# A change to a kernel

A Trainium2 kernel in raw Bass. Each change is traced through the code before it is run; then its result is given, and at the end why.

## The inputs

From the reference program:

~~~python
D_MODEL = 2048
BATCH = 1
SEQ = 256
DEPTH = 1
CHUNK = 64
Q_BLOCK = 128
HEAD_DIM = 128
D_MIX = D_MODEL
D_SB = D_MIX // 2
D_CH = D_MIX - D_SB
N_HEADS_SB = D_SB // HEAD_DIM
N_HEADS_CH = D_CH // HEAD_DIM
LEFT_CHUNKS = 8
BAND = LEFT_CHUNKS + 1
REL_CLIP = 256
N_REL = REL_CLIP + CHUNK
D_IN = 4 * D_SB + 4 * D_CH
NORM_EPS = 1e-6
NEG_BIG = -1e30
MLA_NOPE = 128
MLA_ROPE = 64
MLA_V = 128
MLA_HEADS = D_MODEL // MLA_V
MLA_Q_RANK = 768
MLA_KV_RANK = 512
MLA_QK = MLA_NOPE + MLA_ROPE
ROPE_THETA = 10000.0
SWA_HEAD_DIM = 64
SWA_HEADS = D_MODEL // SWA_HEAD_DIM
SWA_KV_HEADS = 4
SWA_GROUP = SWA_HEADS // SWA_KV_HEADS
WINDOW = 128
BLOCK = 128
REL_BUCKETS = 32
REL_MAX_DIST = 128
D_FF = 5632
CONV_WIDTH = 3
EPS = 1e-6
NEG = -1e30
MLA_IN = MLA_Q_RANK + MLA_KV_RANK + MLA_ROPE
SWA_Q = SWA_HEADS * SWA_HEAD_DIM
SWA_KV = SWA_KV_HEADS * SWA_HEAD_DIM
N_BRANCH = 2
IN_COLS = MLA_IN + SWA_Q + 2 * SWA_KV + N_BRANCH * D_MODEL
_drawn_inputs = setup_inputs
def setup_inputs(seed=0):
    out = dict(first_inputs(seed))
    for name, value in second_inputs(seed + 1).items():
        if name != "x":
            out[name + "_2"] = value
    return out
def setup_inputs(seed=0):
    import zlib
    import numpy as np
    out = dict(_drawn_inputs(seed))
    spreads = {}
    factors = {'norm_g': 6.122,
     'q_norm_g': 8.0,
     'k_norm_g': 8.0,
     'rel_bias': 8.0,
     'g_q_lat_2': 50.392,
     'g_kv_lat_2': 23.096,
     'sinks_2': 56.128,
     'conv_b_2': 200.0,
     'c_2': 3.509,
     'w_ada_2': 3.298,
     'b_ada_2': 8.0,
     'g_pre_mix_2': 8.0,
     'g_post_mix_2': 8.0,
     'w_in_2': 4.818,
     'w_uq_2': 5.144,
     'w_ukv_2': 4.839,
     'rel_bias_2': 44.38,
     'w_o_2': 4.82,
     'g_pre_ffn_2': 8.0,
     'g_post_ffn_2': 8.0,
     'w_up_2': 4.689,
     'conv_w_2': 4.679,
     'w_down_2': 4.686}
    for name, (base, spread) in spreads.items():
        noise = np.random.default_rng([zlib.crc32(name.encode()), seed]).standard_normal(out[name].shape)
        drawn = base * np.exp(spread * noise) if base else spread * noise
        out[name] = __import__('jax').numpy.asarray(drawn.astype(out[name].dtype))
    for name, factor in factors.items():
        out[name] = (out[name] * factor).astype(out[name].dtype)
    return out
~~~

## The kernel

This version passes the check below. Parts that the changes do not touch are left out, as marked.

~~~python
from contextlib import ExitStack, contextmanager
import numpy as np
import concourse.bass as bass
from concourse import mybir
F32 = mybir.dt.float32
F32R = mybir.dt.float32r
BF16 = mybir.dt.bfloat16
ALU = mybir.AluOpType
ACT = mybir.ActivationFunctionType
AX = mybir.AxisListType
ds = bass.ds
P = 128
SEQ = 256
ST = SEQ // P
D = 2048
KT = D // P
PANEL = 512
SLOTS = KT // 2
AHEAD = 3
RING = 4
EPS = 1e-6
NEG = -1e30
HD = 128
N_A = N_B = 8
CHUNK = 64
REL_CLIP = 256
N_REL = REL_CLIP + CHUNK
MLA_H, ROPE, Q_RANK, KV_RANK = 16, 64, 768, 512
QT, VT = Q_RANK // P, KV_RANK // P
LAT = Q_RANK + KV_RANK + ROPE
SWA_H, SWA_G, SWA_D, WINDOW, BUCKETS = 32, 4, 64, 128, 32
BAND = 2 * WINDOW
FF = 5632
FT = FF // P
TOEP = 384
C_NORM, C_PREMIX, C_POSTMIX, C_PREFFN, C_POSTFFN, C_C, C_QLAT, C_KVLAT, C_QN, C_KN = (
    0, 32, 48, 64, 80, 16, 96, 102, 106, 107)
C_ADA, C_CONVB, C_CONVW = 128, 256, 384
PARAM_ROWS = [108, 96, FT * 2, FT * 2, FT * 2, FT * 2]
SH1, SC1, GT1, SH2, SC2, GT2 = range(6)
class Tally:
    def __init__(self, eng, credits):
        self.eng, self.credits = eng, credits
# ... lines 44 to 47 left out
        if self.i is not None and key in self.stride:
# ... lines 49 to 52 left out
    def ready(self, sem, k=1):
        return self._next(("ready", sem.name), k) + self.credits.get(sem.name, 0)
    def free(self, sem, k=1):
        return self._next(("free", sem.name), k)
    def skip(self, sem, k=1, what="ready"):
        self._next((what, sem.name), k)
    @contextmanager
    def loop(self, n, **strides):
        keys = {}
        for name, k in strides.items():
            what, sem = name.split("_", 1)
            keys[(what, sem)] = k
        before = dict(self.count)
        with self.eng.Fori(0, n) as i:
            self.i, self.stride = i, keys
            yield i
            self.i = None
        for key in {*self.count, *keys}:
            moved = self.count.get(key, 0) - before.get(key, 0)
            if moved != keys.get(key, 0):
                raise ValueError(f"{key}: moved {moved}, stride {keys.get(key, 0)}")
            self.count[key] = before.get(key, 0) + n * moved
def block_kernel(nc, x, norm_g, w_in, q_norm_g, k_norm_g, rel_bias, w_out, c_2, w_ada_2, b_ada_2,
# ... lines 76 to 79 left out
    with ctx:
# ... lines 81 to 83 left out
        credits = {"chunk_used": RING, "acc_free0": 1, "acc_free1": 1,
                   "ada_done": 2, "qk_transposed": 1, "qkT_full": 1, "scores_done": 1, "s_read": 1,
                   "p_transposed": 1, "pT_full": 1, "o_ready": 1, "o_done": 1,
                   "bias_used": 2, "gates_used": 1, "conv_sum": 4, "y_done": 2,
                   "sb_w_done": 2, "sb_o_ready": 1, "sb_o_done": 1, "sb_transposed": 1, "sb_qkT": 1,
                   "sb_zdone": 1, "sb_cum": 1}
        def sem(name):
            s = ctx.enter_context(nc.semaphore(name))
            semaphores[name] = s
            return s
# ... lines 94 to 100 left out
        ada_raw = sb("ada_raw", [P, 2, 1024])
        arena = sb("arena", [P, 19584])
        def rows(at, width):
            return arena[:, at:at + ST * width].rearrange("p (s n) -> p s n", s=ST)
        X = rows(0, D)
        QKV_B = rows(0, 3 * N_B * HD)
        QKV_A = rows(6144, 3 * N_A * HD)
        ADA_1 = arena[:, 12288:12288 + 2 * D]
        ADA_SC2 = arena[:, 16384:16384 + D]
        PARAM = arena[:, 16384:16384 + 768].rearrange("p (t n) -> p t n", t=6)
# ... lines 111 to 120 left out
        G_MIX = arena[:, 8192:8192 + D]
        G_FFN = arena[:, 4096:4096 + D]
# ... lines 123 to 132 stand in the diff
        pT = sb("pT", [P, 2, 384])
# ... lines 134 to 139 left out
        ident = sb("ident", [P, P])
# ... lines 141 to 145 left out
        ones = sb("ones", [P, P])
        col = sb("col", [P, 6 * P])
        mod = sb("mod", [P, 6, KT])
# ... lines 149 to 157 left out
        GATES = (rows(18432, PANEL), rows(12288, PANEL))
# ... lines 159 to 163 left out
        PS = ctx.enter_context(nc.psum_tensor("PS", [P, 8, 512], F32))
# ... lines 165 to 172 stand in the diff
        expanded = pT[0:SWA_H, 1, 0:383]
# ... lines 174 to 182 left out
        win_dram = nc.dram_tensor("window_bias", (SWA_H, TOEP), F32, kind="Internal").ap()
# ... lines 184 to 187 left out
        acc_free = [sem("acc_free0"), sem("acc_free1")]
# ... lines 189 to 191 left out
        ada_done = sem("ada_done")
# ... lines 193 to 204 left out
        act_step, dve_step, pool_step = sem("act_step"), sem("dve_step"), sem("pool_step")
# ... lines 206 to 208 left out
        rows_T = sem("rows_T")
# ... lines 210 to 215 left out
        sums_b_ready, mean_b_ready, inv_b_ready = sem("sums_b_ready"), sem("mean_b_ready"), sem("inv_b_ready")
# ... lines 217 to 223 stand in the diff
        lat_inv = sem("lat_inv")
        q_acc, q_out = sem("q_acc"), sem("q_out")
# ... lines 226 to 232 stand in the diff
        down_done, bank_squared, h_ready, fin_ready = (
            sem("down_done"), sem("bank_squared"), sem("h_ready"), sem("fin_ready"))
        fin_diag, fin_sum, fin_act = sem("fin_diag"), sem("fin_sum"), sem("fin_act")
        def give(eng, *names):
            for name in names:
                eng.nop().then_inc(semaphores[name], credits[name])
# ... lines 239 to 252 left out
        DVE_PANEL = dict(ready_hi_ready=8)
        START_B = (1, 3)
        SKEW = 4
        UNITS = tuple((j, (s,)) for s in range(ST) for j in range(SKEW)) + \
            tuple((j, tuple(range(ST))) for j in range(SKEW, SLOTS))
        GROUPS = tuple((j, tuple(range(ST))) for j in range(SLOTS))
        T_SEAM_2 = 8 + 8
        T_SEAM_4 = T_SEAM_2 + len(UNITS) + 5 + 8
        X_PIECES = ((0, 256), (256, 512), (512, 1024), (1024, 1536), (1536, D))
        COLUMNS = ((0, 1), (2, 3), (4,), (5,), (6,), (7,), (), ())
# ... lines 263 to 269 stand in the diff
            return None if odd or who is None else (*who, j % 4)
# ... lines 271 to 279 stand in the diff
        N_PANELS = 16 + 4 + 3 + 1 + 4 + 4 + 4 + 4
        UQ, N_UQ, N_UKV = 4 * (HD + ROPE), 4 * QT, 4 * VT
        @block.sync
        def _(sp):
# ... lines 284 to 299 left out
            def load_ada(row, c0):
                j = n_ada[0] % 2
                n_ada[0] += 1
                sp.wait_ge(ada_done, T.free(ada_done))
                sp.dma_start(ada_raw[:, j, :], w_ada_2[0, ds(row, P), ds(c0, 1024)]).then_inc(ada_landed[j], 16)
            def panel(w, c0, following, beside=None, width=PANEL, block=lambda j: j):
                for slot in range(SLOTS):
                    if slot + RING < SLOTS:
                        load_chunk(w, block(slot + RING), c0, width=width)
                    else:
                        following(slot + RING - SLOTS)
                    if beside is not None:
                        beside(slot)
            def panels(n, w, c0, following, beside=None, block=lambda j: j, **strides):
                strides = dict(ready_lo_ready=8, **strides)
                if n > 1:
                    with T.loop(n - 1, **strides) as i:
                        panel(w, i * PANEL + c0, lambda j: load_chunk(w, block(j), i * PANEL + (c0 + PANEL)),
                              None if beside is None else lambda slot: beside(i, slot), block=block)
                last = c0 + PANEL * (n - 1)
                panel(w, last, following, None if beside is None else lambda slot: beside(n - 1, slot), block=block)
            def upto(w, c0, block=lambda j: j):
                return lambda j: load_chunk(w, block(j), c0)
# ... lines 323 to 354 left out
            def ada_piece(part, first, slots=(0, 2, 4, 6)):
                def beside(i, slot):
                    if slot in slots:
                        n = first + slots.index(slot)
                        load_ada(i * (len(slots) * P // 2) + n // 2 * P, part * D + 1024 * (n % 2))
                return beside
# ... lines 361 to 386 left out
            for j in range(N_UKV):
                load_ukv(j + RING) if j + RING < N_UKV else load_chunk(W_IN2, j + RING - N_UKV, LAT)
# ... lines 389 to 395 stand in the diff
            def load_down(kt, half):
                load(w_down_2[0, ds(kt * P, P), 1024 * half:1024 * (half + 1)])
            def sh2_beside(p):
                def beside(slot):
                    if slot in O_PIECES[p]:
                        kt, half = late_piece(p, slot)
# ... lines 402 to 428 left out
            for k, (s, b) in enumerate(FINAL_ORDER):
                cols = slice(PANEL * b, PANEL * (b + 1))
                if (s, b) in BY_PE:
                    sp.wait_ge(fin_act, BY_PE.index((s, b)) + 1)
                else:
                    sp.wait_ge(fin_ready, sum(p not in BY_PE for p in FINAL_ORDER[:k + 1]))
                sp.dma_start(out[0, s * P:(s + 1) * P, cols], X[:, s, cols]).then_inc(stored, 16)
            sp.wait_ge(stored, 16 * 4 * ST)
# ... lines 437 to 442 stand in the diff
            nc.gpsimd.memset(ident[:], 0.0).then_inc(pool_step, 1)
            nc.gpsimd.memset(zero_c[:], 0.0).then_inc(pool_step, 1)
            pool.wait_ge(pool_step, 2)
            select(ident[:], ALU.not_equal, 0, 1, -1, 1.0).then_inc(const_ready, 1)
            for dst, v in ((ident_b, 0.0), (tri, -1.0), (below, 1.0), (neg_b, NEG), (ones, 1.0), (minus1, -1.0)):
                nc.gpsimd.memset(dst[:], v).then_inc(pool_step, 1)
# ... lines 449 to 490 left out
            def rope(dst, src, heads, done):
# ... lines 492 to 498 left out
                nc.gpsimd.tensor_tensor(dst[:, :, 0:w], src, cosT[:, :, 0:w], ALU.mult).then_inc(pool_step, 1)
# ... lines 500 to 506 stand in the diff
                    nc.gpsimd.dma_start(dst[:, :, ROPE * e:ROPE * (e + 1)], src.rearrange("(s p) n -> p s n", p=P))\
                        .then_inc(rope_landed, 16)
# ... lines 509 to 514 stand in the diff
            pool.wait_ge(acc_zeroed, 3)
            for e in range(2):
                nc.gpsimd.memset(krT[e][ROPE * (1 - e):ROPE * (2 - e), :], 0.0).then_inc(pool_step, 1)
                pool.wait_ge(pool_step, T.ready(pool_step))
            rope(stage_r, KR[:], 1, pool_step)
            pool.wait_ge(pool_step, T.ready(pool_step))
            nc.gpsimd.tensor_copy(stage_r[:, :, ROPE:2 * ROPE], stage_r[:, :, 0:ROPE]).then_inc(kr_staged, 1)
            pool.wait_ge(kr_ready, 1)
            pool.wait_ge(kv_inv_ready, 1)
# ... lines 524 to 529 stand in the diff
                for j in range(2):
# ... lines 531 to 536 stand in the diff
# ... lines 537 to 541 left out
            pool.wait_ge(acc_free[1], credits["acc_free1"] + 16 + 4 + 4 + 1)
            def window_bias(pair):
                b = pair % 2
                pool.wait_ge(bias_used, T.free(bias_used))
                src = bass.AP(win_dram.tensor, 2 * pair * TOEP, [[1, P], [TOEP, 2], [1, BAND]])
# ... lines 547 to 559 left out
            pool.wait_ge(o_ready, credits["o_ready"] + N_B + MLA_H)
            nc.gpsimd.memset(ADA_SH2[1], 0.0).then_inc(acc_zeroed, 1)
# ... lines 562 to 576 stand in the diff
# ... lines 577 to 790 left out
            def panel(start=None, before=None, func=None, gates=GATES[1], ahead=0, more=0):
                for slot in range(SLOTS):
                    if slot >= ahead:
                        split()
                    if func is not None and slot == (SLOTS - 1 if start else SLOTS - 2):
                        table_for(func)
                    if slot == SLOTS - 1 and func is not None:
                        gate(func, gates, inv_x if func == ACT.Silu else None)
                        for _ in range(more):
                            split()
                        if func == ACT.Silu:
                            nc.scalar.preload_act_table_set("natural_log_exp_and_others")
                    heads(slot, start, before)
# ... lines 804 to 886 left out
            for g in range(4):
                for k in range(QT):
# ... lines 889 to 897 left out
                    if g == 0 and k < 4:
                        part, s = divmod(k, ST)
                        act.wait_ge(acc_free[s], 1 + 16 + 4 + 3)
                        square(LATR[:, s, 0:Q_RANK] if part == 0 else LATR[:, s, Q_RANK:Q_RANK + KV_RANK],
                               squares[:, k:k + 1])
                    if g == 0 and k == 3:
# ... lines 904 to 909 stand in the diff
# ... lines 910 to 997 left out
            def up_panel(before, odd, last=False):
                for slot in range(SLOTS):
# ... lines 1000 to 1002 left out
                    if slot < 2:
                        cross(slot, (0 if odd else B_UP1) + slot)
                    if slot in (4, 5):
# ... lines 1006 to 1015 stand in the diff
            rest_of_first_panel(*seam_4)
            with T.loop(10, **{k: 4 * v for k, v in LANDED.items()}, free_chunk_used=16,
# ... lines 1018 to 1026 left out
                taps(42 + b, b, credits["conv_sum"] + FT + 2)
# ... lines 1028 to 1058 left out
        def _(dve):
# ... lines 1060 to 1067 left out
            def link(ins):
                ins.then_inc(dve_step, 1)
                dve.wait_ge(dve_step, T.ready(dve_step))
# ... lines 1071 to 1102 left out
            def ada(acc, half, kt):
                j = n_ada[0] % 2
                n_ada[0] += 1
                dve.wait_ge(ada_landed[j], T.ready(ada_landed[j], 16))
                part = acc[:, 1024 * half:1024 * (half + 1)]
                dve.wait_ge(ada_done, T.ready(ada_done, 0))
                nc.vector.scalar_tensor_tensor(out=part, in0=ada_raw[:, j, :], scalar=silu_c[:, ds(kt, 1)],
# ... lines 1110 to 1128 stand in the diff
                nc.vector.scalar_tensor_tensor(out=gains[:, j, :], in0=mod[:, part, :], scalar=1.0,
                                               in1=col[:, g:g + KT], op0=ALU.add, op1=ALU.mult).then_inc(mod_ready, 1)
                dve.wait_ge(mod_ready, T.ready(mod_ready))
# ... lines 1132 to 1272 left out
            ADA = dict(ready_ada_landed0=32, ready_ada_landed1=32, ready_ada_done=4)
# ... lines 1274 to 1283 left out
            def ada_piece(acc, p, slot, first, slots=(0, 2, 4, 6)):
                if slot in slots:
                    n = first + slots.index(slot)
                    ada(acc, n % 2, p * (len(slots) // 2) + n // 2)
# ... lines 1288 to 1386 left out
            OUTP = dict(**DP, **ADA)
            def add_out(c0, bank=0, rows=range(ST)):
                dve.wait_ge(x_again, 32)
                for s in rows:
                    products(s)
# ... lines 1392 to 1404 stand in the diff
                split()
                ada_piece(ADA_SC2, 0, slot, OUT_PIECES + 8)
# ... lines 1407 to 1444 left out
            for j in range(N_UQ):
# ... lines 1446 to 1454 left out
                if j == 5:
                    dve.wait_ge(kr_T, 1)
                    for s in range(ST):
# ... lines 1458 to 1464 stand in the diff
                    nc.vector.tensor_copy(kv_inv, PS[:, 3, 0:SEQ]).then_inc(kv_inv_ready, 1)
            T.skip(chunk_used, N_UQ + N_UKV)
            dve.wait_ge(kv_inv_ready, 1)
            for g in range(4):
                for k in range(VT):
                    if k == VT - 1:
                        for a in range(2):
# ... lines 1472 to 1475 left out
                                                               ALU.mult)
# ... lines 1477 to 1484 stand in the diff
            HEADS4 = dict(ready_scores_done=4, free_p_transposed=4, ready_s_read=4, ready_p_done=4, ready_o_ready=4)
            def panel(p, start, before, out, acc=None):
                for slot in range(SLOTS):
                    split()
                    if acc is not None:
                        ada_piece(acc, p, slot, 0)
                    elif slot == SLOTS - 1:
                        out(p)
                    heads(slot, start, before)
                if acc is not None:
# ... lines 1495 to 1501 stand in the diff
                return QN_T[:, ds(p * (4 * SEQ), 4 * SEQ)].rearrange("p (h s n) -> p h s n", h=4, s=ST)[:, :, s, :]
# ... lines 1503 to 1507 left out
                last.then_inc(gates_used, 1)
# ... lines 1509 to 1514 stand in the diff
                panel(i + 1, ("swa", i + 1), ("swa", i), gate_mla, ADA_GT1)
            dve.wait_ge(acc_zeroed, 4)
# ... lines 1517 to 1524 left out
            def gates_panel(p, before=None, last=False):
# ... lines 1526 to 1537 stand in the diff
            nc.vector.nop().then_inc(rows_ready, 2)
            def sh2_piece(p, slot):
                if slot in O_PIECES[p]:
                    kt, half = late_piece(p, slot)
# ... lines 1542 to 1556 stand in the diff
                    gated(s, squares=True)
                    nc.vector.tensor_tensor(MIX[:, s, cols], PS[:, 2 * ((i + 1) % 2) + s, :], G_MIX[:, cols],
                                            ALU.mult).then_inc(acc_free[s], 1)
            def dots(p, rows=range(ST)):
                cols = slice(PANEL * p, PANEL * (p + 1))
                for s in rows:
                    dve.wait_ge(acc_free[s], 1 + N_PANELS - 4 + p + 1)
# ... lines 1564 to 1570 stand in the diff
            for p in range(1, 3):
# ... lines 1572 to 1577 stand in the diff
            for slot in range(SLOTS - AHEAD):
                split()
            def residual(s, *quarters):
                for q in quarters:
                    cols = slice(PANEL * q, PANEL * (q + 1))
# ... lines 1583 to 1609 left out
# ... lines 1610 to 1616 stand in the diff
# ... lines 1617 to 1649 left out
            def up_panel(before, odd, kt=None, last=False):
                for slot in range(SLOTS):
# ... lines 1652 to 1662 left out
                    if slot in (5, 6):
                        product(before + (slot - 5), slot - 5)
# ... lines 1665 to 1671 stand in the diff
                up_panel(i * 4 + 2, False, i * 2 + 1)
            with T.loop(2, **UP) as i:
# ... lines 1674 to 1688 left out
            dve.wait_ge(y_done, credits["y_done"] + FT)
            with T.loop(10, ready_hi_ready=4, ready_y_hi=2) as i:
                for j in range(2):
# ... lines 1692 to 1699 stand in the diff
# ... lines 1700 to 1742 left out
        def _(pe):
# ... lines 1744 to 1752 left out
            def chunk(slot, kts, a_hi=None, a_lo=None, width=PANEL, k0=0, bank=0, wait=True):
                a_hi, a_lo = a_hi or aT_hi, a_lo or aT_lo
                m = n[0] % RING
                n[0] += 1
                pe.wait_ge(lo_ready, T.ready(lo_ready))
                wh = w_hi[:, m, :].rearrange("p (k n) -> p k n", k=2)
                wl = w_lo[:, m, :].rearrange("p (k n) -> p k n", k=2)
                for s in range(ST):
                    if slot == 0 and wait:
                        pe.wait_ge(acc_free[s], T.free(acc_free[s]))
                    for k in range(2):
                        kt = 2 * slot + k
                        mm = three(PS[:, bank + s, 0:width], a_hi[:, k0 + kt, s * P:(s + 1) * P], a_lo[:, k0 + kt, s * P:(s + 1) * P],
                                   wh[:, k, 0:width], wl[:, k, 0:width], kt == 0, kt == kts - 1)
                    if slot == kts // 2 - 1 and s == 0:
                        mm.then_inc(acc_ready, 1)
                mm.then_inc(chunk_used, 1)
# ... lines 1770 to 1788 left out
            def keep_busy(n, bank):
                for _ in range(n):
                    pe.transpose(PS[:, bank, 0:P], ident[:], ident[:])
# ... lines 1792 to 1824 left out
            def turned_panel(src, step):
                base = T.ready(aT_ready, 8) - 8
                for slot in range(SLOTS):
                    pe.wait_ge(aT_ready, base + slot + 1)
                    step(slot, lambda n: pe.wait_ge(aT_ready, base + n))
                    if slot in (2, 3):
# ... lines 1831 to 1851 stand in the diff
                if kind == "mla":
                    for s in range(ST):
                        tr = pe.transpose(PS[:, B_S1, P * s:P * (s + 1)], stage_r[:, s, :], ident[:])
                    tr.then_inc(qk_transposed, 1)
                    return
                for qk in range(1 if kind == "swa" and j else 2):
                    for s in range(ST):
                        tr = pe.transpose(PS[:, B_T, SEQ * qk + P * s:SEQ * qk + P * (s + 1)], stage[:, s, qk, :], ident[:])
# ... lines 1860 to 1971 left out
            pe.wait_ge(o_done, credits["o_done"] + N_B)
            def values(kind, i, j):
# ... lines 1974 to 1984 stand in the diff
                        else:
                            head_O(h[0], values(*h), *((2, SWA_D) if h[0] == "swa" else ()))
                    if h := due(slot, 3, start, before):
                        sb_C(h[2] % 2) if h[0] == "sb" else head_P(h[0])
                    if h := due(slot, 1, start, before):
                        if h[0] == "mla":
                            mla_S(h[1], h[2])
                        else:
                            sb_Z(h[2] % 2) if h[0] == "sb" else head_S(h[0])
                    if h := due(slot, 0, start, before):
                        if h[0] == "sb":
                            sb_T()
                        elif h[0] == "swa" or h[2] % 2 == 0:
                            head_T(h[0], h[2])
# ... lines 1999 to 2002 left out
            turning_panel(gated_heads, credits["gates_used"] + 3)
# ... lines 2004 to 2017 stand in the diff
# ... lines 2018 to 2020 left out
            base = T.ready(aT_ready, len(UNITS)) - len(UNITS)
# ... lines 2022 to 2077 left out
            for g in range(4):
                for kt in range(QT):
                    m = n[0] % RING
                    n[0] += 1
                    first, last = kt == 0, kt == QT - 1
                    pe.wait_ge(lo_ready, T.ready(lo_ready))
                    for a in range(2):
                        if first:
                            pe.wait_ge(q_out, 3 * g + a - 2) if g else pe.wait_ge(acc_free[a], T.free(acc_free[a], 0) + 1)
# ... lines 2087 to 2089 left out
                    if first and g:
                        pe.wait_ge(q_out, 3 * g)
# ... lines 2092 to 2101 stand in the diff
                            mm = pe.matmul(PS[:, 3, P * s:P * (s + 1)], ones[:], diag[:, s, :], start=True, stop=True)
                        mm.then_inc(kv_spread, 1)
            pe.wait_ge(kv_inv_ready, 1)
            for g in range(4):
                for kt in range(VT):
# ... lines 2107 to 2116 stand in the diff
                            pe.wait_ge(k_out, 2 * g + a - 1) if g else pe.wait_ge(q_out, 10 + a)
                        mm = columns_pair(a, m, [2 * HD * (2 * a + e) for e in range(2)], QT + kt, first, last)
# ... lines 2119 to 2127 left out
            HEADS4 = dict(ready_stage_full=4, free_qkT_full=4, ready_qkT_full=4, free_s_read=4,
# ... lines 2129 to 2135 stand in the diff
            with T.loop(3, **PE_PANEL, **HEADS4) as i:
                panel(("swa", i + 1), ("swa", i))
# ... lines 2138 to 2142 left out
# ... lines 2143 to 2156 stand in the diff
                    chunk(slot, KT, bank=2 * ((p + 1) % 2))
# ... lines 2158 to 2166 stand in the diff
# ... lines 2167 to 2170 left out
                bank = (B_UP1 if odd else 0) + 2 * (slot % 2)
# ... lines 2172 to 2199 left out
            for slot in range(SLOTS):
# ... lines 2201 to 2204 left out
                if slot < SKEW:
# ... lines 2206 to 2208 left out
                    mm.then_inc(rows_T, 1)
            with T.loop(10, ready_lo_ready=16, free_conv_sum=4) as i:
                for odd in (True, False):
                    for slot in range(SLOTS):
# ... lines 2213 to 2222 stand in the diff
                    mm = three(PS[:, 4 * s + 2 * half + c, :], aT_hi[:, j, s * P:(s + 1) * P],
                               aT_lo[:, j, s * P:(s + 1) * P], w_hi[:, at, cols], w_lo[:, at, cols], first, last)
# ... lines 2225 to 2227 left out
                    mm.then_inc(chunk_used, 1)
# ... lines 2229 to 2235 stand in the diff
                    pe.wait_ge(conv_sum, credits["conv_sum"] + FT + 2)
# ... lines 2237 to 2304 left out
~~~

## The check

Each version is built for the chip and then run in the instruction-level simulator with its race detector on. The run must end, and the outputs must be finite and agree with the reference within bounds. A version can fail by a data race, a semaphore race, a deadlock, NaN or inf, wrong values, a read of memory that it has not written, or a refusal by the build. The simulator fills memory that was never written with NaN and refuses most reads of bytes that still belong to an earlier tile.

## Change 1, to the kernel above

~~~diff
--- before.py
+++ after.py
@@ -123,10 +123,13 @@
         H_FFN = rows(6144, D)
         YT = arena[:, 6144:6144 + FT * SEQ].rearrange("p (f t) -> p f t", f=FT)
         JUNK = arena[:, 10240:10240 + 8 * PANEL].rearrange("p (b n) -> p b n", b=8)
-        B_MIX = arena[:, 4096:4096 + D]
         ADA_GT1 = arena[:, 6144:6144 + D]
         ADA_SH2 = [arena[:, at:at + D] for at in (14336, 10240)]
         ADA_GT2 = arena[:, 17408:17408 + D]
+        SUM_SH1, SUM_SC1, SUM_SC2 = [arena[:, at:at + D] for at in (8192, 10240, 12288)]
+        SUM_SH2 = [arena[:, at:at + D] for at in (16384, 14336)]
+        SUM_GT1 = arena[:, 4096:4096 + D]
+        SUM_GT2 = ada_raw[:, :, :].rearrange("p a n -> p (a n)")
         stage = sb("stage", [P, ST, 2, HD])
         qkT = sb("qkT", [P, 2 * SEQ])
         s_sb = sb("s_sb", [P, 2, 384])
@@ -165,8 +168,6 @@
         B_T, B_S0, B_S1, B_P, B_O = 2, 3, 4, 5, 7
         B_G = 6
         B_UP1 = 4
-        ADA_W = PANEL // KT
-        B_MOD = 3
         B_Z = ((4, 3), (6, 5))
         table = qkT[0:BUCKETS + 1, 0:SWA_H]
         hot = pT[0:BUCKETS + 1, 0, 0:383]
@@ -217,7 +218,7 @@
         sb_staged, sb_transposed, sb_qkT = sem("sb_staged"), sem("sb_transposed"), sem("sb_qkT")
         sb_zdone, sb_ln, sb_spdone, sb_cum = sem("sb_zdone"), sem("sb_ln"), sem("sb_spdone"), sem("sb_cum")
         sb_w_done, sb_o_ready, sb_o_done = sem("sb_w_done"), sem("sb_o_ready"), sem("sb_o_done")
-        ada_cols, mod_ready = sem("ada_cols"), sem("mod_ready")
+        mod_ready = sem("mod_ready")
         win_cols, win_ready, win_stored = sem("win_cols"), sem("win_ready"), sem("win_stored")
         x_saved = sem("x_saved")
         kr_staged, kr_T, kr_ready = sem("kr_staged"), sem("kr_T"), sem("kr_ready")
@@ -226,7 +227,9 @@
         k_acc, k_out, v_acc, v_out = sem("k_acc"), sem("k_out"), sem("v_acc"), sem("v_out")
         kv_diag, kv_spread, kv_inv_ready = sem("kv_diag"), sem("kv_spread"), sem("kv_inv_ready")
         acc_zeroed, row_landed, ffn_row_landed = sem("acc_zeroed"), sem("row_landed"), sem("ffn_row_landed")
-        spread_done, g_read, g_copied = sem("spread_done"), sem("g_read"), sem("g_copied")
+        ada_whole, ada_cols_read, gt1_summed, gt2_summed = (
+            sem("ada_whole"), sem("ada_cols_read"), sem("gt1_summed"), sem("gt2_summed"))
+        gt1_row_landed, ffn_gain_landed = sem("gt1_row_landed"), sem("ffn_gain_landed")
         conv_b, conv_sum = sem("conv_b"), sem("conv_sum")
         conv_a, conv_d, conv_s, y_done = sem("conv_a"), sem("conv_d"), sem("conv_s"), sem("y_done")
         y_hi, y_ready = sem("y_hi"), sem("y_ready")
@@ -263,7 +266,6 @@
         EARLY = 6
         LATE_COLUMNS = ((), (), (), (6,), (7,), (), (), ())
         B_ROT = 4
-        B_SPREAD = 4
         def due(slot, after, start, before):
             j, odd = divmod(slot - after, 2)
             who = start if j >= 0 else before
@@ -271,9 +273,9 @@
         GATE_PIECES = ((1, 3, 5, 7), (1, 3, 5, 7), (1, 5, 7), (3, 7))
         OUT_PIECES = sum(len(q) for q in GATE_PIECES)
         THIRD_PIECES = (0, 4)
-        O_PIECES = ((0, 2, 4, 6), (0, 1, 2, 4, 5, 6), (0, 1, 2, 4, 5, 6), ())
+        O_PIECES = ((0, 2, 4, 6), (0, 2, 4, 6), (), ())
         def late_piece(p, slot):
-            n = sum(len(q) for q in O_PIECES[:p]) + O_PIECES[p].index(slot)
+            n = 8 + sum(len(q) for q in O_PIECES[:p]) + O_PIECES[p].index(slot)
             return SLOTS + n // 2, n % 2
         FINAL_ORDER = ((0, 0), (0, 1), (0, 2), (0, 3), (1, 0), (1, 2), (1, 1), (1, 3))
         BY_PE = ((1, 2), (1, 3))
@@ -389,7 +391,12 @@
             C_G = C_KVS + 2 * SWA_G * SWA_D
             panels(4, W_IN2, LAT, upto(W_IN2, C_G))
             panels(4, W_IN2, C_G, upto(W_IN2, C_G + D), ada_piece(GT1, 0), free_ada_done=4)
-            panels(4, W_IN2, C_G + D, upto(W_O, 0), ada_piece(GT1, 16), free_ada_done=4)
+            gt1 = ada_piece(GT1, 16)
+            def gt1_and_sh2(i, slot):
+                gt1(i, slot)
+                if slot in (1, 5):
+                    load_ada(i * P + SLOTS * P, SH2 * D + 1024 * (slot // 5))
+            panels(4, W_IN2, C_G + D, upto(W_O, 0), gt1_and_sh2, free_ada_done=6)
             def load_up(j, c0):
                 src = w_up_2[0, 4 * P * (j // 2):4 * P * (j // 2 + 1), ds(c0 + (j % 2) * FF, 2 * P)]
                 load(src.rearrange("(k p) n -> p k n", p=P))
@@ -437,6 +444,16 @@
         @block.gpsimd
         def _(pool):
             T = Tally(pool, credits)
+            def whole(dst, acc):
+                nc.gpsimd.partition_all_reduce(dst, acc, P, bass.bass_isa.ReduceOp.add).then_inc(pool_step, 1)
+                pool.wait_ge(pool_step, T.ready(pool_step))
+            def own_columns(t):
+                t = t.rearrange("p (k n) -> p k n", k=KT)
+                nc.gpsimd.affine_select(out=t, in_=t, compare_op=ALU.is_ge, fill=0.0, base=0,
+                                        pattern=[[0, KT], [1, P]], channel_multiplier=-1).then_inc(pool_step, 1)
+                pool.wait_ge(pool_step, T.ready(pool_step))
+                nc.gpsimd.affine_select(out=t, in_=t, compare_op=ALU.is_ge, fill=0.0, base=0,
+                                        pattern=[[0, KT], [-1, P]], channel_multiplier=1).then_inc(ada_whole, 1)
             def select(dst, keep_if, base, channel, step, fill):
                 return nc.gpsimd.affine_select(out=dst, in_=dst, compare_op=keep_if, fill=fill, base=base,
                                                pattern=[[step, dst.shape[1]]], channel_multiplier=channel)
@@ -500,7 +517,14 @@
                 pool.wait_ge(pool_step, T.ready(pool_step))
                 nc.gpsimd.tensor_tensor(dst[:, :, 0:w], dst[:, :, 0:w], tmp_r[:, :, 0:w], ALU.add).then_inc(done, 1)
             T.skip(pool_step, 15)
-            pool.wait_ge(mod_ready, 2)
+            gate_pieces = credits["ada_done"] + 64 + OUT_PIECES
+            pool.wait_ge(ada_done, gate_pieces - 4)
+            pool.wait_ge(rows_T, T_SEAM_2)
+            whole(SUM_SH1, ADA_1[:, 0:D])
+            own_columns(SUM_SH1)
+            pool.wait_ge(ada_done, gate_pieces - 1)
+            whole(SUM_SC1, ADA_1[:, D:2 * D])
+            own_columns(SUM_SC1)
             nc.gpsimd.memset(ADA_SH2[0], 0.0).then_inc(acc_zeroed, 1)
             for dst, src in ((cosT, rope_cos), (sinT, rope_sin)):
                 for e in range(2):
@@ -509,6 +533,9 @@
             pool.wait_ge(rows_ready, 4)
             for s in range(ST):
                 nc.gpsimd.dma_start(x1_dram[s * P:(s + 1) * P, :], X[:, s, :]).then_inc(x_saved, 16)
+            pool.wait_ge(ada_done, credits["ada_done"] + 64 + 32)
+            whole(SUM_SC2, ADA_SC2)
+            own_columns(SUM_SC2)
             pool.wait_ge(rope_landed, 64)
             pool.wait_ge(acc_free[1], credits["acc_free1"] + 16 + 4 + 3)
             pool.wait_ge(mask_ready, 2)
@@ -524,6 +551,9 @@
             def stage_mla(pair):
                 pool.wait_ge(qk_transposed, T.free(qk_transposed))
                 rope(stage_r, QR[:, :, ds(pair * 2 * ROPE, 2 * ROPE)], 2, stage_full)
+            pool.wait_ge(ada_done, credits["ada_done"] + 64 + 32 + 16)
+            whole(SUM_SH2[0], ADA_SH2[0])
+            own_columns(SUM_SH2[0])
             pool.wait_ge(q_out, 12)
             T.skip(qk_transposed, N_B, "free")
             with T.loop(4, free_qk_transposed=2, ready_pool_step=2) as i:
@@ -531,6 +561,8 @@
                     stage_mla(i * 2 + j)
             pool.wait_ge(o_ready, credits["o_ready"] + N_B + MLA_H // 2)
             nc.gpsimd.memset(ADA_GT1, 0.0).then_inc(acc_zeroed, 1)
+            pool.wait_ge(acc_zeroed, 4)
+            nc.gpsimd.dma_start(ADA_GT1[0:1, :], b_ada_2[:, GT1 * D:(GT1 + 1) * D]).then_inc(gt1_row_landed, 16)
             def stage_swa(group, j):
                 pool.wait_ge(qk_transposed, T.free(qk_transposed))
                 last = nc.gpsimd.tensor_copy(stage[:, :, 0, :], QS[:, :, ds(group * PANEL + j * P, P)])
@@ -562,15 +594,21 @@
             nc.gpsimd.dma_start(G_MIX, bass.AP(g_post_mix_2.tensor, 0, [[0, P], [1, D]])).then_inc(row_landed, 16)
             pool.wait_ge(x_saved, 32)
             pool.wait_ge(gates_used, credits["gates_used"] + 4 + 4 + 4)
-            nc.gpsimd.dma_start(B_MIX, bass.AP(b_ada_2.tensor, GT1 * D, [[0, P], [1, D]])).then_inc(row_landed, 16)
             for s in range(ST):
                 nc.gpsimd.dma_start(X[:, s, :], x1_dram[s * P:(s + 1) * P, :]).then_inc(x_again, 16)
+            pool.wait_ge(ada_done, credits["ada_done"] + 64 + 32 + 16 + 32 + 8)
+            nc.gpsimd.partition_all_reduce(SUM_GT1, ADA_GT1, P, bass.bass_isa.ReduceOp.add).then_inc(gt1_summed, 1)
             pool.wait_ge(rows_T, T_SEAM_4)
             nc.gpsimd.memset(ADA_GT2, 0.0).then_inc(acc_zeroed, 1)
             pool.wait_ge(acc_zeroed, 6)
             nc.gpsimd.dma_start(ADA_GT2[0:1, :], b_ada_2[:, GT2 * D:(GT2 + 1) * D]).then_inc(ffn_row_landed, 16)
+            pool.wait_ge(ada_done, credits["ada_done"] + 64 + 96)
+            whole(SUM_SH2[1], ADA_SH2[1])
+            own_columns(SUM_SH2[1])
             pool.wait_ge(rows_ready, 8)
-            nc.gpsimd.dma_start(G_FFN, bass.AP(g_post_ffn_2.tensor, 0, [[0, P], [1, D]])).then_inc(ffn_row_landed, 16)
+            nc.gpsimd.dma_start(G_FFN, bass.AP(g_post_ffn_2.tensor, 0, [[0, P], [1, D]])).then_inc(ffn_gain_landed, 16)
+            pool.wait_ge(ada_done, credits["ada_done"] + 64 + 96 + 32)
+            nc.gpsimd.partition_all_reduce(SUM_GT2, ADA_GT2, P, bass.bass_isa.ReduceOp.add).then_inc(gt2_summed, 1)
         @block.scalar
         def _(act):
             T = Tally(act, credits)
@@ -904,6 +942,7 @@
                         act.nop().then_inc(var_ready, 1)
                         root(2, 2 * ST)
             act.wait_ge(lat_inv, 1)
+            act.wait_ge(ada_cols_read, 3)
             for g in range(4):
                 for k in range(VT):
                     if k == VT - 1:
@@ -1006,10 +1045,6 @@
                         silu(slot - 4)
                         if last:
                             y_split(slot - 4, slot - 2)
-                    if last and slot == 6:
-                        act.wait_ge(spread_done, 3)
-                        nc.scalar.activation(ADA_GT2, PS[:, 0:4, :].rearrange("p b n -> p (b n)"), ACT.Copy)\
-                            .then_inc(g_copied, 1)
                     if last and slot == 7:
                         for b in range(2):
                             cross(b, B_UP1 + b, (0,))
@@ -1110,19 +1145,15 @@
                                                in1=part, op0=ALU.mult, op1=ALU.add).then_inc(ada_done, 1)
                 T.skip(ada_done)
             n_ada = [0]
-            def mod_columns(part):
-                dve.wait_ge(ada_cols, T.ready(ada_cols))
-                columns = PS[:, B_MOD, :].rearrange("p (k n) -> p k n", k=KT)[:, :, 0]
-                nc.vector.tensor_tensor(mod[:, part, :], columns, mod[:, part, :], ALU.add)\
-                    .then_inc(mod_ready, 1)
-                T.skip(mod_ready)
-            def mod_sums(part, bank):
-                dve.wait_ge(ada_cols, T.ready(ada_cols))
+            def mod_sums(part, src, before=None):
+                dve.wait_ge(ada_whole, T.ready(ada_whole))
                 total = tmp_b[:, 0, :]
-                link(nc.vector.tensor_reduce(total, PS[:, bank:bank + 4, :].rearrange("p b (k n) -> p (b k) n", k=4),
-                                             AX.X, ALU.add))
-                nc.vector.tensor_tensor(mod[:, part, :], total, col[:, C_ADA + KT * part:C_ADA + KT * (part + 1)],
-                                        ALU.add).then_inc(mod_ready, 1)
+                nc.vector.tensor_reduce(total, src.rearrange("p (k n) -> p k n", k=KT), AX.X, ALU.add)\
+                    .then_inc(ada_cols_read, 1)
+                dve.wait_ge(ada_cols_read, T.ready(ada_cols_read))
+                if before is None:
+                    before = col[:, C_ADA + KT * part:C_ADA + KT * (part + 1)]
+                nc.vector.tensor_tensor(mod[:, part, :], total, before, ALU.add).then_inc(mod_ready, 1)
                 T.skip(mod_ready)
             def gain(j, g, part):
                 dve.wait_ge(mod_ready, T.ready(mod_ready, 0))
@@ -1392,13 +1423,13 @@
                     nc.vector.tensor_tensor(X[:, s, ds(c0, PANEL)], X[:, s, ds(c0, PANEL)], PS[:, bank + s, :],
                                             ALU.add).then_inc(acc_free[s], 1)
             turned_panel(lambda slot: ada_piece(ADA_SC2, 0, slot, OUT_PIECES), lambda: add_out(0, 2))
-            mod_sums(SH1, B_ROT)
+            mod_sums(SH1, SUM_SH1)
             for slot in range(SLOTS):
                 if slot == SLOTS - 1:
                     add_out(PANEL)
                 split()
                 ada_piece(ADA_SC2, 0, slot, OUT_PIECES + 4)
-            mod_sums(SC1, B_ROT)
+            mod_sums(SC1, SUM_SC1)
             for slot in range(SLOTS):
                 if slot == SLOTS - 1:
                     add_out(2 * PANEL)
@@ -1458,7 +1489,7 @@
                         last = nc.vector.tensor_scalar(diag[:, s, :], ident[:], stat[:, 12 + s:13 + s], None, ALU.mult)
                     last.then_inc(kv_diag, 1)
                 if j == 7:
-                    mod_sums(SC2, B_UP1)
+                    mod_sums(SC2, SUM_SC2)
                     gain(1, C_PREFFN, SC2)
                 if j == 9:
                     dve.wait_ge(kv_spread, 1)
@@ -1477,8 +1508,6 @@
                             last.then_inc(k_out, 1)
                     split()
                     j = VT * g + k
-                    if j == 9:
-                        mod_sums(SH2, B_UP1)
             for t in range(ST):
                 nc.vector.tensor_scalar(minus_sink[:, t, :], sink[:], -1.0, None, ALU.mult)
             dve.wait_ge(mask_ready, 2)
@@ -1495,7 +1524,7 @@
                     out(p)
             def qs_out(p):
                 copy_out(lambda s: QS[:, s, ds(p * PANEL, PANEL)])
-            panel(0, ("mla", 0), None, qs_out)
+            panel(0, ("mla", 0), None, lambda p: (mod_sums(SH2, SUM_SH2[0]), qs_out(p)))
             with T.loop(3, **DP, **HEADS4, ready_dve_step=8) as i:
                 panel(i + 1, ("mla", i + 1), ("mla", i), qs_out)
             def QO(s, p):
@@ -1509,6 +1538,7 @@
             for s in range(ST):
                 T.skip(acc_free[s], 4 + 4 + 4)
             dve.wait_ge(acc_zeroed, 4)
+            dve.wait_ge(gt1_row_landed, 16)
             panel(0, ("swa", 0), ("mla", 3), gate_mla, ADA_GT1)
             with T.loop(3, **OUTP, **HEADS4, ready_win_landed0=32, ready_win_landed1=32, ready_bias_used=4,
                         ready_acc_free0=1, ready_acc_free1=1, ready_dve_step=8) as i:
@@ -1526,12 +1556,16 @@
                 for slot in range(SLOTS):
                     split()
                     ada_piece(ADA_GT1, p, slot, 16)
+                    if slot in (1, 5):
+                        ada(ADA_SH2[1], slot // 5, p + SLOTS)
                     heads(slot, None, before)
                     if last:
                         turning(slot)
                 gate_swa(p)
+            GATED_ADA = dict(ready_ada_landed0=48, ready_ada_landed1=48, ready_ada_done=6)
+            dve.wait_ge(acc_zeroed, 5)
             gates_panel(0, ("swa", 3))
-            with T.loop(2, **OUTP, ready_acc_free0=1, ready_acc_free1=1, ready_dve_step=2) as i:
+            with T.loop(2, **DP, **GATED_ADA, ready_acc_free0=1, ready_acc_free1=1, ready_dve_step=2) as i:
                 gates_panel(i + 1)
             gates_panel(3, last=True)
             dve.wait_ge(gates_used, credits["gates_used"] + 4 + 4 + 4)
@@ -1542,15 +1576,10 @@
                     ada(ADA_SH2[1], half, kt)
             def o_slot(slot):
                 sh2_piece(0, slot)
-                if slot in (3, 6):
-                    half = slot // 6
-                    cols = slice(1024 * half, 1024 * (half + 1))
-                    dve.wait_ge(spread_done, half + 1)
-                    dve.wait_ge(row_landed, 32)
-                    nc.vector.tensor_tensor(B_MIX[:, cols], PS[:, B_SPREAD:B_SPREAD + 2, :].rearrange("p b n -> p (b n)"),
-                                            B_MIX[:, cols], ALU.add).then_inc(g_read, 1)
-                    dve.wait_ge(g_read, half + 1)
-                    link(nc.vector.tensor_tensor(G_MIX[:, cols], B_MIX[:, cols], G_MIX[:, cols], ALU.mult))
+                if slot == 6:
+                    dve.wait_ge(row_landed, 16)
+                    dve.wait_ge(gt1_summed, 1)
+                    link(nc.vector.tensor_tensor(G_MIX, SUM_GT1, G_MIX, ALU.mult))
             def o_out(i, rows=range(ST)):
                 cols = slice(PANEL * i, PANEL * (i + 1))
                 for s in rows:
@@ -1564,7 +1593,6 @@
                     link(nc.vector.scalar_tensor_tensor(out=DOT, in0=MIX[:, s, cols], scalar=2.0 / D, in1=X[:, s, cols],
                                                         op0=ALU.mult, op1=ALU.mult,
                                                         accum_out=sums[:, 8 * s + p:8 * s + p + 1]))
-            dve.wait_ge(acc_zeroed, 5)
             turned_panel(o_slot, lambda: o_out(0))
             dve.wait_ge(x_again, 64)
             dots(0)
@@ -1572,6 +1600,8 @@
                 for slot in range(SLOTS - 1):
                     split()
                     sh2_piece(p, slot)
+                    if p == 2 and slot == 3:
+                        mod_sums(SH2, SUM_SH2[1], mod[:, SH2, :])
                 o_out(p)
                 split()
                 dots(p)
@@ -1610,7 +1640,6 @@
             inverse_rms(1, 1)
             mean_of_sum(1)
             residual(1, 0)
-            mod_columns(SH2)
             inverse_rms(3, 1)
             diagonal(1, 3)
             residual(1, 1)
@@ -1665,7 +1694,7 @@
                     if slot in (0, 7) and kt is not None:
                         ada(ADA_GT2, slot // 7, kt)
             rest_of_first_panel(lambda slot: None, GROUPS)
-            dve.wait_ge(ffn_row_landed, 32)
+            dve.wait_ge(ffn_row_landed, 16)
             UP = dict(ready_hi_ready=16, ready_conv_b=4, ready_conv_a=4, ready_dve_step=4, ready_conv_s=4)
             with T.loop(8, **UP, ready_ada_landed0=32, ready_ada_landed1=32, ready_ada_done=4) as i:
                 up_panel(i * 4, True, i * 2)
@@ -1692,8 +1721,9 @@
                     split()
                     y_split(i * 2 + (j + 3), (j + 1) % 2)
                     split()
-            dve.wait_ge(g_copied, 1)
-            link(nc.vector.tensor_tensor(G_FFN, ADA_GT2, G_FFN, ALU.mult))
+            dve.wait_ge(ffn_gain_landed, 16)
+            dve.wait_ge(gt2_summed, 1)
+            link(nc.vector.tensor_tensor(G_FFN, SUM_GT2, G_FFN, ALU.mult))
             with T.loop(FT // 2 - 13, ready_hi_ready=4, ready_y_hi=2) as i:
                 for j in range(2):
                     split()
@@ -1831,21 +1861,6 @@
                         if slot == 2:
                             pe.wait_ge(rows_ready, T.ready(rows_ready, 2))
                         transpose_group(slot + 4, src, banks=B_ROT)
-            def spread(acc, bank, parts):
-                for b, part in enumerate(parts):
-                    mm = pe.matmul(PS[:, bank + b, :], ones[:], acc[:, PANEL * part:PANEL * (part + 1)], start=True,
-                                   stop=True)
-                mm.then_inc(spread_done, 1)
-            def ada_transpose(acc, bank):
-                for k in range(KT):
-                    tr = pe.transpose(PS[:, bank + k // 4, P * (k % 4):P * (k % 4 + 1)], acc[:, P * k:P * (k + 1)],
-                                      ident[:])
-                tr.then_inc(ada_cols, 1)
-            def ada_reduce(acc):
-                for k in range(KT):
-                    mm = pe.matmul(PS[:, B_MOD, ADA_W * k:ADA_W * (k + 1)], acc[:, P * k:P * (k + 1)], ones[:, 0:ADA_W],
-                                   start=True, stop=True)
-                mm.then_inc(ada_cols, 1)
             def head_T(kind, j=0):
                 pe.wait_ge(stage_full, T.ready(stage_full))
                 pe.wait_ge(qkT_full, T.free(qkT_full))
@@ -1974,11 +1989,9 @@
                 if kind == "mla":
                     return lambda s: V[:, s, ds(i * (4 * HD) + j * HD, HD)]
                 return lambda s: KVS[:, s, ds(i * SWA_D + SWA_G * SWA_D, SWA_D)]
-            def panel(start=None, before=None, columns_read=None):
+            def panel(start=None, before=None):
                 for slot in range(SLOTS):
                     chunk(slot, KT)
-                    if columns_read is not None and slot == 0:
-                        pe.wait_ge(mod_ready, columns_read)
                     if h := due(slot, 4, start, before):
                         if h[0] == "sb":
                             sb_O(h[1] * 4 + h[2])
@@ -2004,14 +2017,9 @@
             turned_panel(gated_heads, lambda slot, columns: chunk(slot, KT, bank=2, wait=False))
             for s in range(ST):
                 T.skip(acc_free[s], 1, "free")
-            pe.wait_ge(ada_done, credits["ada_done"] + 64 + OUT_PIECES)
-            ada_transpose(ADA_1[:, 0:D], B_ROT)
-            for slot in range(SLOTS):
-                chunk(slot, KT)
-            pe.wait_ge(mod_ready, 1)
-            ada_transpose(ADA_1[:, D:2 * D], B_ROT)
-            for slot in range(SLOTS):
-                chunk(slot, KT)
+            for _ in range(2):
+                for slot in range(SLOTS):
+                    chunk(slot, KT)
             for slot in range(SKEW):
                 chunk(slot, KT)
             def rows_0_T():
@@ -2092,10 +2100,6 @@
                     for s in range(ST):
                         mm = rows_of(PS[:, 2, SEQ * s:SEQ * (s + 1)], s, m, (HD + ROPE, HD), kt, first and s == 0, last)
                     mm.then_inc(chunk_used, 1)
-                    if (g, kt) == (0, 1):
-                        pe.wait_ge(kr_ready, 1)
-                        pe.wait_ge(ada_done, credits["ada_done"] + 64 + 32)
-                        ada_transpose(ADA_SC2, B_UP1)
                     if (g, kt) == (1, 1):
                         pe.wait_ge(kv_diag, 1)
                         for s in range(ST):
@@ -2107,10 +2111,6 @@
                     m = n[0] % RING
                     n[0] += 1
                     first, last = kt == 0, kt == VT - 1
-                    if first and g == 2:
-                        pe.wait_ge(mod_ready, 4)
-                        pe.wait_ge(ada_done, credits["ada_done"] + 64 + 32 + 16)
-                        ada_transpose(ADA_SH2[0], B_UP1)
                     pe.wait_ge(lo_ready, T.ready(lo_ready))
                     for a in range(2):
                         if first:
@@ -2129,7 +2129,7 @@
                           ready_p_done=4, free_pT_full=4, ready_pT_full=4, free_o_done=4)
             pe.wait_ge(k_out, 8)
             pe.wait_ge(v_out, 8)
-            panel(("mla", 0), columns_read=6)
+            panel(("mla", 0))
             for i in range(3):
                 panel(("mla", i + 1), ("mla", i))
             panel(("swa", 0), ("mla", 3))
@@ -2143,14 +2143,6 @@
             turning_panel(gated_rows, credits["gates_used"] + 4 + 4 + 3)
             def o_step(slot, columns):
                 chunk(slot, KT, bank=2, wait=False)
-                if slot == 2:
-                    columns(EARLY)
-                if slot in (2, 5):
-                    if slot == 2:
-                        pe.wait_ge(ada_done, credits["ada_done"] + 64 + 32 + 16 + 32)
-                    else:
-                        pe.wait_ge(g_read, 1)
-                    spread(ADA_GT1, B_SPREAD, (0, 1) if slot == 2 else (2, 3))
             turned_panel(gated_rows, o_step)
             for p in range(1, 3):
                 for slot in range(SLOTS):
@@ -2158,9 +2150,7 @@
             for slot in range(SKEW):
                 chunk(slot, KT)
             row_by_row(range(SKEW, SLOTS), 0)
-            pe.wait_ge(ada_done, credits["ada_done"] + 64 + 96)
-            pe.wait_ge(acc_free[1], 1 + N_PANELS - 1)
-            ada_reduce(ADA_SH2[1])
+            keep_busy(24, 2)
             def up_views(m):
                 return [t[:, m, :].rearrange("p (k n) -> p k n", k=4) for t in (w_hi, w_lo)]
             def up_chunk(slot, odd, columns=None):
@@ -2213,10 +2203,7 @@
                         up_chunk(slot, odd)
             for slot in range(SLOTS):
                 up_chunk(slot, True)
-                if slot == 4:
-                    pe.wait_ge(ada_done, credits["ada_done"] + 64 + 96 + 32)
-                    pe.wait_ge(conv_sum, credits["conv_sum"] + FT - 2)
-                    spread(ADA_GT2, 0, range(4))
+            pe.wait_ge(conv_sum, credits["conv_sum"] + FT - 2)
             def down(j, at, s, half, first, last, used=False):
                 for c in range(2):
                     cols = slice(PANEL * c, PANEL * (c + 1))
@@ -2229,7 +2216,6 @@
             def taken(k):
                 n[0] += k
                 return [(n[0] - k + j) % RING for j in range(k)]
-            pe.wait_ge(g_copied, 1)
             at = taken(4)
             for s in range(ST):
                 if s == 1:
~~~

### Trace

1. The hunks, in order.
- Arena: `B_MIX` goes. New views are `SUM_SH1` 8192..10240, `SUM_SC1` 10240..12288, `SUM_SC2` 12288..14336, `SUM_SH2` at 16384 and 14336, `SUM_GT1` 4096..6144, and `SUM_GT2` on `ada_raw`.
- `ADA_W`, `B_MOD`, `B_SPREAD` go.
- Semaphores `ada_cols`, `spread_done`, `g_read`, `g_copied` go; six new ones come.
- `O_PIECES` shrinks to 4+4; `late_piece` starts at n = 8.
- SP: `gt1_and_sh2` adds two loads per panel, stride 6.
- Pool: `whole` (`partition_all_reduce`), `own_columns` (two `affine_select`), five column sums, two gate sums, a bias row DMA into `ADA_GT1`.
- ACT: `wait_ge(ada_cols_read, 3)` added; the `g_copied` copy removed.
- DVE: `mod_sums` reads SBUF, call sites move, `gates_panel` gains SH2 pieces, `G_MIX` and `G_FFN` use the new sums.
- PE: `spread`, `ada_transpose`, `ada_reduce` and their waits go; `keep_busy(24, 2)` is added.

2. Is the arithmetic kept? With base 0, multiplier -1 and step 1, the first select keeps n - p >= 0; the second keeps p - n >= 0. Only n = p survives, so `tensor_reduce` over n gives partition p the value of column 128k + p, as the transposes did. The DMA adds `b_ada` GT1 once, in row 0, after `pool.wait_ge(acc_zeroed, 4)`. DVE holds on `gt1_row_landed` 16 before its first piece. The values agree.

3. Do the SH2 pieces cover kt 8..15 once? Gate panels: DVE `ada(ADA_SH2[1], slot // 5, p + SLOTS)` gives kt 8 (p = 0), 9, 10, 11 (p = 3), halves 0 and 1. SP loads row `i * P + SLOTS * P`, the same rows, in the same slot order 0, 1, 2, 4, 5, 6. `late_piece(0, 0)` gives n = 8, kt 12, half 0; `late_piece(1, 6)` gives n = 15, kt 15, half 1. Six pieces per panel alternate buffers, three each, 3 × 16 = 48, matching `GATED_ADA`. SP's stride 6 matches too.

4. Do the `ada_done` thresholds fit? `OUT_PIECES` = 4+4+3+2 = 13, so `gate_pieces` = 79 and the waits are 75 and 78. Which pieces write `ADA_1` at those counts sits in lines left out. Total before GT2: 64 + 32 + 16 + 16 + 24 + 8 = 160 = 64 + 96, which agrees with the kept constant. `64 + 32 + 16 + 32 + 8` is the end of the gate panels, so `ADA_GT1` is whole. DVE chains pieces through `T.ready(ada_done, 0)`, so each count names one set of pieces.

5. Does `pool_step` stay countable? `whole` and `own_columns` each increment once and wait once through `T.ready`. All calls are outside `T.loop(4, ..., ready_pool_step=2)`. Each select reads the previous Pool result behind that wait; the Trainium skill, GPSIMD Engine Reference, says that consecutive Pool instructions are no barrier between cores. `ada_whole` is raised five times and awaited five times, in the order SH1, SC1, SC2, SH2[0], SH2[1].

6. Is `memset(ADA_SH2[0])` still ordered without `pool.wait_ge(mod_ready, 2)`? `ADA_SH2[0]` is 14336..16384, the same bytes as `ADA_1[:, D:2 * D]` (12288 + 2048). The reader is now `whole(SUM_SC1, ...)`, whose completion Pool awaits on `pool_step` before the memset. That wait replaces the old one. `SUM_SC2` overwrites `ADA_1[:, 0:D]` after the same kind of wait, and `SUM_SH2[0]` overwrites `ADA_SC2` after `whole(SUM_SC2, ...)`. `SUM_SC2` also covers `GATES[1]` at 12288.

7. Can Pool and DVE wait on each other? DVE `mod_sums(SC2)` at j = 7 needs `ada_whole` 3. Pool reaches it after `rows_ready` 4 and `ada_done` 98, both raised before that loop. The fourth sum follows `kv_inv_ready` 1, raised at j = 9, and DVE needs it only at slot 7 of the first MLA panel. Pool then waits `q_out` 12. The fifth sum needs `rows_T` `T_SEAM_4` and `ada_done` 162. The pieces end in DVE's panel p = 1 and DVE waits at p = 2, slot 3. `T_SEAM_4` lies before Pool's older wait `rows_ready` 8; its exact raising line is left out. No cycle appears in the printed lines.

8. `mod_sums(SH2, SUM_SH2[0])` inside `panel(0, ...)`: it runs outside the loop, so strides hold. The last call `mod_sums(SH2, SUM_SH2[1], mod[:, SH2, :])` reads `mod` written many linked steps earlier. The removed `mod_columns(SH2)` raised `mod_ready` once, and so does its replacement, so absolute counts keep their totals.

9. Does anything overwrite a sum before DVE reads it? ACT's new wait protects `SUM_SC2`. `ADA_SH2[1]` at 10240 is zeroed after `o_ready` 1 + 8 + 16, long after `SUM_SC1` is read. `SUM_GT1` takes the bytes of `B_MIX`, behind the same `x_saved` and `gates_used` waits; `G_FFN` lands there after `rows_ready` 8, later than `o_slot` 6. DVE's first write to `ADA_SH2[1]` now has `dve.wait_ge(acc_zeroed, 5)` ahead of it. Users of 8192, 14336 and 16384 at those moments are in lines left out.

10. `SUM_GT2` on `ada_raw`: the wait 2 + 64 + 96 + 32 = 194 is the last piece (8 trips × 4 = 32), so every load has landed and been read. DVE reads it after `gt2_summed` 1 and `ffn_gain_landed` 16. `ffn_row_landed` now has one DMA and is awaited at 16.

11. `keep_busy(24, 2)` writes `PS[:, 2, 0:P]` with the wait `pe.wait_ge(acc_free[1], 1 + N_PANELS - 1)` removed. Is bank 2 free? O panel 2 uses bank `2 * ((2 + 1) % 2)` = 2, with s = 0 in bank 2 and s = 1 in bank 3. `N_PANELS` = 40. `o_out(i)` brings `acc_free[s]` to 1 + 36 + i + 1, so `o_out(2)` gives 40, the removed value, which guarded bank 3. The last panel's slot 0 waits `T.free(acc_free[s])` for its own banks 0 and 1. In strict sequence that count includes the previous panel's release; with banks alternating it may lag by one.

12. Testing the lag. PE skips one `free` beside each `wait=False` panel or does not; the first site has `T.skip(acc_free[s], 1, "free")`, and after `turned_panel(gated_rows, o_step)` no skip is printed before `for p in range(1, 3)`. Without it the counts lag: p = 1 (banks 0, 1) waits 37, p = 2 (banks 2, 3) waits 38 = `o_out(0)`, the last panel (banks 0, 1) waits 39 = `o_out(1)`. That lag explains the explicit wait for 40 in the old code. So `acc_free` does not order `o_out(2)` before `keep_busy`.

13. Does `lo_ready` close it? DVE runs seven `split()`, then `o_out(p)`, then one more `split()`, and `dots(2)` waits `acc_free[s]` 40 for both s. The following `range(SLOTS - AHEAD)` = 5 splits come after that wait, and PE's `row_by_row(range(SKEW, SLOTS), 0)` needs those chunks through `lo_ready`. The chain is `o_out(2)` complete, DVE wait, split, `lo_ready`, PE, `keep_busy`. Bank 2 is released, provided `row_by_row` (left out) consumes `lo_ready` as `chunk` does. ACT's squaring of bank 2 is awaited in `gated(s, squares=True)`, also left out.

14. Other PE removals: `columns(EARLY)`, `g_read` and `mod_ready` waits guarded banks that `spread` and `ada_transpose` used. `pe.wait_ge(g_copied, 1)` guarded banks 0..3; the kept `conv_sum` FT - 2 wait covers them before `down`.

15. Legality: Pool operands are all SBUF fp32. On the partition width or library needs of `partition_all_reduce` the Trainium skill does not say.

16. Weighing: no fault is certain in the printed lines. The riskiest access is `keep_busy(24, 2)` on bank 2, closed by `dve.wait_ge(acc_free[s], ...)` in `dots(2)` ahead of the later splits. Possible faults, in order: a race on a reused arena range or the early waits 75 and 78, then a build refusal of `partition_all_reduce`. A pass is the forecast.

Verdict before the run: it passes the check (chance of passing: 57 in 100).

### Result

The version failed with a data race.

~~~text
RaceCondition: Serialization hazard (Pool instruction with Q7 core 4 writing SBUF partitions 64-79 then Pool instruction with Q7 core 0 writing SBUF partitions 64-79): the earlier instruction is Pool instruction #75 and engine Pool is only synchronized with Pool instructions through #74 when the current instruction issues; two Q7 cores both reading, or both writing, the same 16 SBUF partitions at the same time can corrupt data and hang the Pool engine (seen on trn2 hardware). Make the Pool engine wait for the earlier instruction's completion before it issues the current one.
Earlier instruction:
I-1854 :  PL TensorScalarAffineSelect wait:S[pool_step]>=21 out=[dt.float32@arena_set+12288:[[19584, 128], [1, 2048]]] in=[R[Pool_zero], dt.float32@arena_set+12288:[[19584, 128], [1, 2048]]] base=0 pattern=[[0, 16], [-1, 128]] channel_multiplier=1 compare_op=AluOpType.is_ge fill_value=nan  update:S[ada_whole]++1
Current instruction:
I-1859 :  PL Memset wait:S[acc_zeroed]>=3 out=[dt.float32@qkT_set+32768:[[512, 64], [1, 256]]] mode=Const constant=0  update:S[pool_step]++1
~~~

## Trying a fix

The message pairs Pool instruction #75, the second select of `own_columns(SUM_SC2)`, with the `memset` of `krT[0]`. The select covers 128 partitions, so core 4 writes 64-79. The `memset` starts at partition 64, so core 0 writes 64-79. The select raises only `ada_whole`, for which Pool never waits; Pool is synchronized through #74, and `acc_zeroed` 3 belongs to an older `memset`. The second select of `own_columns` in change 1 set this off. Pool has to await that completion. A wait inside the helper covers all five calls, while one at the `memset` would leave four open. The sum into `SUM_GT1` likewise raises only `gt1_summed` before the `memset` of `ADA_GT2`; a Pool wait closes that as a precaution.

~~~diff
--- before.py
+++ after.py
@@ -455,4 +455,5 @@
                 nc.gpsimd.affine_select(out=t, in_=t, compare_op=ALU.is_ge, fill=0.0, base=0,
                                         pattern=[[0, KT], [-1, P]], channel_multiplier=1).then_inc(ada_whole, 1)
+                pool.wait_ge(ada_whole, T.ready(ada_whole))
             def select(dst, keep_if, base, channel, step, fill):
                 return nc.gpsimd.affine_select(out=dst, in_=dst, compare_op=keep_if, fill=fill, base=base,
@@ -599,4 +600,5 @@
             pool.wait_ge(ada_done, credits["ada_done"] + 64 + 32 + 16 + 32 + 8)
             nc.gpsimd.partition_all_reduce(SUM_GT1, ADA_GT1, P, bass.bass_isa.ReduceOp.add).then_inc(gt1_summed, 1)
+            pool.wait_ge(gt1_summed, 1)
             pool.wait_ge(rows_T, T_SEAM_4)
             nc.gpsimd.memset(ADA_GT2, 0.0).then_inc(acc_zeroed, 1)
~~~

Each new wait names an increment of the Pool instruction just issued, so neither can add a cycle. `ada_whole` has no credit, and the five calls stand outside the loops, so `T.ready(ada_whole)` counts 1 to 5. The `memset` at partition 64 then starts after the select. The remaining risk is a second fault behind the first: another user of 16384..18432 while `SUM_SH2[0]` lives there, or bank 2 under `keep_busy`. Those users are partly left out, so a pass is only moderately likely. Chance of passing: 66 in 100.

The patched version passed the check.

The run confirms that the patched version passes the simulator's check; it was not run on a chip. The wait in `own_columns` cures the fault, giving up Pool's overlap past each last select. "would leave four open" overstates: their printed followers, such as `memset(ADA_SH2[0], 0.0)`, start at partition 0. The `gt1_summed` wait, called a precaution, was not tested alone, so its need is unproven. The risk at 16384..18432 rested partly on left-out lines.

## Why change 1 failed

The rule comes from the message: two Q7 cores must not both read, or both write, the same 16 SBUF partitions at once, even where the bytes lie in different tensors. Before the change, `pool.wait_ge(acc_zeroed, 3)` covered the preceding Pool compute instruction, `memset(ADA_SH2[0], 0.0)`.

The message reports corruption and hangs seen on trn2. The Trainium skill, GPSIMD Engine Reference, agrees that consecutive Pool instructions are no barrier between cores.

The trace in hindsight. Step 5 stopped one instruction short. It states "Each select reads the previous Pool result behind that wait", which checks what precedes each select and never what follows the last one. It counts `ada_whole` as "awaited five times" without noting that all five waits are on DVE. No step asks whether Pool instructions on different bytes need an order.

No step set the `krT` `memset`, which starts at partition 64, beside the select before it, or asked which Pool instruction `acc_zeroed` 3 still covered. Step 16's "no fault is certain in the printed lines" is false: the last select, the `memset` and Pool's waits between them are all printed.

The counts in steps 4, 10 and 11 (75, 78, 160, 194, 40) recount correctly. The risks ranked in step 16, `keep_busy(24, 2)`, the waits 75 and 78 and `partition_all_reduce`, all stand in the patched version, which passed in the simulator.

To carry over. When a change adds Pool instructions whose last one signals only another engine, find the Pool compute instructions that follow it.
